# A change to a kernel

A Trainium2 kernel in Tile. Each change is traced through the code before it is run; then its result is given, and at the end why.

## The inputs

From the reference program:

~~~python
D_MODEL = 1024
BATCH = 1
SEQ = 512
DEPTH = 2
HEAD_DIM = 64
ROPE_THETA = 500000.0
ROPE_FRAC = 4
QBLK = 128
EPS = 1e-6
DIFF_HEADS = 4
DIFF_DC = HEAD_DIM // 2
DIFF_DV = HEAD_DIM
MLSTM_HEADS = 4
MLSTM_DQK = HEAD_DIM
MLSTM_DV = HEAD_DIM
MLSTM_CHUNK = 64
CONV_W = 4
SB_HEADS = 4
SB_D = HEAD_DIM
DSA_HEADS = 4
DSA_D = HEAD_DIM
IDX_HEADS = 8
IDX_D = 32
DSA_TOPK_MAX = 256
N_BRANCH = 4
BRANCH_W = 4 * HEAD_DIM
D_FF = 2816
N_IN = sum(w for _, w in IN_COLS)
kernel_name = "hybrid_gated_diff_mlstm_stickbreak_dsa"
_drawn_inputs = setup_inputs
def setup_inputs(seed: int = 0) -> dict:
    key = jax.random.key(seed)
    ks = jax.random.split(key, 24)
    nrm = lambda k, shape, s: jax.random.normal(k, shape, jnp.float32) * s
    gain = lambda k, shape: 1.0 + 0.01 * jax.random.normal(k, shape, jnp.float32)
    ml_w = 2 * MLSTM_HEADS * MLSTM_DQK
    i_bias = nrm(ks[10], (DEPTH, MLSTM_HEADS), 0.1)
    f_bias = jnp.linspace(3.0, 6.0, MLSTM_HEADS)[None, :] + nrm(ks[11], (DEPTH, MLSTM_HEADS), 0.1)
    positions = (jnp.arange(SEQ, dtype=jnp.int32)[None, :]
                 + jax.random.randint(ks[1], (BATCH, 1), 0, 1024, dtype=jnp.int32))
    return {
        "x": nrm(ks[0], (BATCH, SEQ, D_MODEL), 1.0),
        "positions": positions,
        "ffn1_norm": gain(ks[2], (DEPTH, D_MODEL)),
        "ffn1_w_gu": nrm(ks[3], (DEPTH, D_MODEL, 2 * D_FF), D_MODEL ** -0.5),
        "ffn1_w_down": nrm(ks[4], (DEPTH, D_FF, D_MODEL), D_FF ** -0.5),
        "mix_norm": gain(ks[5], (DEPTH, D_MODEL)),
        "w_in": nrm(ks[6], (DEPTH, D_MODEL, N_IN), D_MODEL ** -0.5),
        "diff_qk_norm": gain(ks[7], (DEPTH, 2, DIFF_DC)),
        "diff_lambda": nrm(ks[8], (DEPTH, 4, DIFF_DC), 0.1),
        "diff_head_norm": gain(ks[9], (DEPTH, DIFF_DV)),
        "ml_conv_w": nrm(ks[12], (DEPTH, CONV_W, ml_w), CONV_W ** -0.5),
        "ml_conv_b": nrm(ks[13], (DEPTH, ml_w), 0.01),
        "ml_gate_bias": jnp.stack([i_bias, f_bias], axis=1),
        "ml_head_norm": gain(ks[14], (DEPTH, MLSTM_DV)),
        "dsa_qk_norm": gain(ks[15], (DEPTH, 2, DSA_D)),
        "w_branch": nrm(ks[16], (DEPTH, N_BRANCH, BRANCH_W, D_MODEL), BRANCH_W ** -0.5),
        "w_out": nrm(ks[17], (DEPTH, D_MODEL, D_MODEL), D_MODEL ** -0.5),
        "ffn2_norm": gain(ks[18], (DEPTH, D_MODEL)),
        "ffn2_w_gu": nrm(ks[19], (DEPTH, D_MODEL, 2 * D_FF), D_MODEL ** -0.5),
        "ffn2_w_down": nrm(ks[20], (DEPTH, D_FF, D_MODEL), D_FF ** -0.5),
    }
def setup_inputs(seed=0):
    import zlib
    import numpy as np
    out = dict(_drawn_inputs(seed))
    spreads = {}
    factors = {'ffn1_norm': 6.032,
     'mix_norm': 3.633,
     'diff_qk_norm': 8.0,
     'diff_head_norm': 36.435,
     'ml_conv_b': 47.793,
     'ml_head_norm': 40.606,
     'dsa_qk_norm': 8.0,
     'ffn2_norm': 8.0}
    for name, (base, spread) in spreads.items():
        noise = np.random.default_rng([zlib.crc32(name.encode()), seed]).standard_normal(out[name].shape)
        drawn = base * np.exp(spread * noise) if base else spread * noise
        out[name] = __import__('jax').numpy.asarray(drawn.astype(out[name].dtype))
    for name, factor in factors.items():
        out[name] = (out[name] * factor).astype(out[name].dtype)
    return out
~~~

## The kernel

This version passes the check below. Parts that the changes do not touch are left out, as marked.

~~~python
import math
from collections import deque
from contextlib import ExitStack, nullcontext
from types import SimpleNamespace
import concourse.bass as bass
import concourse.tile as tile
from concourse import mybir
from concourse._compat import with_exitstack
F32 = mybir.dt.float32
FR = mybir.dt.float32r
BF = mybir.dt.bfloat16
I32 = mybir.dt.int32
AF = mybir.ActivationFunctionType
OP = mybir.AluOpType
AX = mybir.AxisListType
PSUM = bass.MemoryType.PSUM
P = 128
T = 512
NT = T // P
D = 1024
KD = D // P
DEPTH = 2
FF = 2816
FJ = FF // P
FPARTS = ((0, 8), (8, 16), (16, 22))
# ... lines 26 to 38 left out
NCONST = _off
NKEEP = CB["ones"][0]
COLS = ("inv32", "inv64", "sgn32", "sgn64", "rot32", "rot64", "nrot32", "nrot64", "eps", "half", "zero", "mone")
SB = {}
_off = 0
for _n, _w in (("n1", 8), ("nm", 8), ("n2", 8), ("dgq", 1), ("dgk", 1), ("dhg", 1), ("mhg", 1), ("sgq", 1),
               ("sgk", 1), ("cw", 16), ("cb", 4), ("gb", 8), ("lam", 128)):
    SB[_n] = (_off, _w)
    _off += _w
NSMALL = _off
A_TILES = ("sq0", "sk0", "sq1", "sk1", "ki", "iq0", "iq1", "fq0", "fk0", "fq1", "fk1", "dq0", "dq1", "kv",
           "mq0", "mq1", "mk0", "mk1", "mo0", "mo1")
AI = {n: i for i, n in enumerate(A_TILES)}
V_GROUPS = ("f", "s", "m")
IDX_US, SB_US, DIFF_US, ML_US, DSA_US = 1.89, 2.64, 3.5, 3.96, 4.46
FIRST_US, LAST_US, WEIGH_US, NORM_US, SPREAD_US, STACK_US = 7.92, 5.41, 3.0, 2.88, 9.2, 9.84
# ... lines 55 to 61 stand in the diff
def trunk_kernel(ctx, tc, xT, pos, consts, small, wgu1, wdn1, wgu2, wdn2, wia, wig, wiv, wbr, wout, out,
                 depth=DEPTH, stages=("ffn1", "mix", "ffn2"), dbg=None):
    nc = tc.nc
    cpool = ctx.enter_context(tc.tile_pool(name="const", bufs=1))
    spool = ctx.enter_context(tc.tile_pool(name="split", bufs=1))
    wpool = ctx.enter_context(tc.tile_pool(name="weights", bufs=1))
    gpool = ctx.enter_context(tc.tile_pool(name="gemm", bufs=GB, space=PSUM))
    V, S, PE, G = nc.vector, nc.scalar, nc.tensor, nc.gpsimd
    def f32(ap):
        return ap.bitcast(F32)
    def split(src, hi, lo, scale=None):
        if scale is None:
            S.activation(hi, src, AF.Copy)
            V.tensor_sub(lo, src, f32(hi))
        else:
            S.activation(hi, src, AF.Copy, scale=scale)
            V.scalar_tensor_tensor(lo, src, scale, f32(hi), op0=OP.mult, op1=OP.subtract)
    clock, issued = [0.0], deque()
    def mm(out, a, b, start, stop):
        ins = PE.matmul(out, a, b, start=start, stop=stop, skip_group_check=True)
        issued.append((clock[0], ins.ins))
        clock[0] += max(math.prod(b.shape[1:]) * (4 if b.dtype == F32 else 1), 256) / 2400
    def flip(out, a, p=0):
        n = p + a.shape[0]
        PE.transpose(out, a, C("ident")[p:n, p:n])
        clock[0] += 0.11
    def mm3(ps, ah, al, bh, bl, start, stop):
# ... lines 89 to 110 stand in the diff
    xh = [spool.tile([P, T], FR, name=f"xh{i}") for i in range(KD)]
    xl = [spool.tile([P, T], FR, name=f"xl{i}") for i in range(KD)]
    sms = []
    for l in range(depth):
        t = cpool.tile([P, NSMALL], F32, name=f"small{l}")
        sms.append(t)
    def C(name):
        o, w = CB[name]
# ... lines 119 to 122 left out
    def sm(l, name, i=None):
        o, w = SB[name]
        return sms[l][:, o:o + w] if i is None else sms[l][:, o + i:o + i + 1]
    def resident():
        pool = ExitStack()
        xp = pool.enter_context(tc.tile_pool(name="resid", bufs=1, side="right", reuse_waits="tile"))
        x[:] = [xp.tile([P, T], F32, name=f"x{i}") for i in range(KD)]
        return pool
    sums = {}
    def open_sums():
        sums["pool"] = ExitStack()
# ... lines 134 to 141 stand in the diff
    def rsqrt_columns(ps, n, v, y, t, eps=EPS):
        if isinstance(eps, float):
            V.tensor_scalar(v, ps[:, :n], eps, None, op0=OP.add)
        else:
            V.tensor_add(v, ps[:, :n], eps)
        V.tensor_scalar(y.bitcast(I32), v.bitcast(I32), -0.5, float(0x5F3759DF), op0=OP.mult, op1=OP.add)
        for c in (3.0, 12.0, 768.0):
            V.tensor_mul(t, v, y)
            V.tensor_mul(t, t, y)
            V.scalar_tensor_tensor(y, t, -c, y, op0=OP.add, op1=OP.mult)
    def rms_rows(psum):
        v, y, t = [cpool.tile([P, NT], F32, name="rms" + i) for i in "vyt"]
        ps = psum()
        for i in range(NT):
            mm(ps[:, i:i + 1], sums["sum"][:, i * P:(i + 1) * P], C("mean")[:, 0:1], i == 0, True)
        rsqrt_columns(ps, NT, v, y, t)
        r = cpool.tile([P, T], F32, name="rrow")
        spread(r.rearrange("p (t f) -> p t f", t=NT), y[:, :, None], P)
        yield
        ps = psum()
        for i in range(NT):
            flip(ps[:, i * P:(i + 1) * P], r[:, i * P:(i + 1) * P])
        S.activation(r, ps, AF.Copy, scale=-1 / 8192)
        yield r
# ... lines 166 to 179 stand in the diff
                hid = {}
                def hidden(j, pg, pu):
                    t = fp.tile([P, T], F32, name="t", bufs=2)
                    u = fp.tile([P, T], F32, name="u", bufs=2)
                    V.tensor_mul(t, pg, r)
                    S.activation(t, t, AF.Silu)
                    V.tensor_mul(u, pu, r)
                    V.tensor_mul(u, u, t)
                    hh = fp.tile([P, T], FR, name=f"hh{j - j0}")
                    hl = fp.tile([P, T], FR, name=f"hl{j - j0}")
                    split(u, hh, hl)
                    hid[j] = (hh, hl)
                if pi == 1 and wgu is wgu1 and l == 0:
                    setup()
                for j in range(j0, j1):
                    wg, wu = gu_tile(j, 0), gu_tile(j, 1)
                    pg = gpool.tile([P, T], F32, name="g")
                    pu = pp.tile([P, T], F32, name="u", bufs=2)
                    if j == 0:
                        for k in range(KD):
                            gu_mm(pg, wg, k, k == 0, k == KD - 1)
# ... lines 201 to 223 stand in the diff
                            nc.sync.dma_start(out[i * P:(i + 1) * P, :], x[i])
                        else:
# ... lines 226 to 231 stand in the diff
        pf = rp.tile([P, T], F32, name="pf")
        V.tensor_copy(pf, pi)
        for d in (32, 64):
            ang = rp.tile([P, T], F32, name="ang", bufs=2)
            V.tensor_scalar(ang, pf, col(f"inv{d}"), None, op0=OP.mult)
            k = rp.tile([P, T], F32, name="k", bufs=2)
            V.tensor_scalar(k, ang, 1.0 / (2.0 * math.pi), ROUND, op0=OP.mult, op1=OP.add)
            V.tensor_scalar(k, k, -ROUND, None, op0=OP.add)
            for part in TWO_PI:
                V.scalar_tensor_tensor(ang, k, -part, ang, op0=OP.mult, op1=OP.add)
            V.tensor_scalar(ang, ang, -math.pi, math.pi, op0=OP.max, op1=OP.min)
            V.tensor_scalar(k, ang, math.pi / 2, -2 * math.pi, op0=OP.is_gt, op1=OP.mult)
            V.scalar_tensor_tensor(k, ang, math.pi / 2, k, op0=OP.add, op1=OP.add)
            V.tensor_scalar(k, k, -math.pi, math.pi, op0=OP.max, op1=OP.min)
            c = cpool.tile([P, T], F32, name=f"cos{d}")
            s = cpool.tile([P, T], F32, name=f"sin{d}")
            S.activation(s, ang, AF.Sin)
            S.activation(c, k, AF.Sin)
            V.tensor_scalar(s, s, col(f"sgn{d}"), None, op0=OP.mult)
            V.tensor_scalar(c, c, col(f"rot{d}"), col(f"nrot{d}"), op0=OP.mult, op1=OP.add)
            cos[d], sin[d] = c, s
# ... lines 253 to 266 stand in the diff
                        if c:
                            normalize(k, y[4 + k % 4], gain(k), r)
                        elif k == 2:
                            rms = rms_rows(psT)
                            next(rms)
                        elif k == KD - 2:
                            r = next(rms)
                    for i in range(c, c + 2):
                        V.scalar_tensor_tensor(y[i], pss[i - c], 0.125 if A_TILES[i][:2] == "sq" else 1.0, r,
                                               op0=OP.mult, op1=OP.mult)
# ... lines 277 to 310 stand in the diff
            return ap[b * w:(b + 1) * w]
        def blk(i, n=P):
            return slice(i * P, i * P + n)
        tasks, units, done, unit, before = [], [], {}, [None], [None]
        issued.clear()
        live = {"z": 0, "a": 0, "o": 0, "ot": 0, "norm": 0}
        def spawn(gen, key=None):
            tasks.append(SimpleNamespace(due=clock[0], cond=None, gen=gen, key=key))
        def resume(task):
# ... lines 320 to 322 left out
            try:
                with tc.issue_after(before[0]) if before[0] else nullcontext():
                    w = next(task.gen)
            except StopIteration as e:
                tasks.remove(task)
                if task.key:
                    done[task.key] = e.value
# ... lines 330 to 334 left out
        def fill():
            if unit[0] is None:
                u = next((u for u in units if all(n in done for n in u.needs) and (not u.z or live["z"] < 3)), None)
                if u is None:
# ... lines 339 to 342 left out
            if next(unit[0], "end") == "end":
                unit[0] = None
            return True
        def run():
            while tasks or units or unit[0]:
                able = [t for t in tasks if t.cond is None or t.cond()]
                due = [t for t in able if t.due <= clock[0]]
                if due:
                    resume(min(due, key=lambda t: t.due))
                elif not fill():
                    resume(min(able, key=lambda t: t.due))
        def get(key):
            yield lambda: key in done
            return done[key]
        def need(name):
# ... lines 358 to 362 left out
            return (yield from get(name))
        def take(what, n):
            yield lambda: live[what] <= n - 1
            live[what] += 1
        def push(name, gen, needs=(), z=0):
            units.append(SimpleNamespace(name=name, gen=gen, needs=needs, z=z))
        def proj_steps(w, ps):
            for k in range(KD):
                mm3(ps, *w(k * P), xh[k], xl[k], k == 0, k == KD - 1)
# ... lines 372 to 378 stand in the diff
            func = func or (lambda z, ps: S.activation(z, ps, AF.Copy, scale=scale))
            with tc.high_priority(offset=EVPRI):
                rest = func(z, ps)
            if callable(rest):
                rest()
            if after:
                spawn(after(z), name)
            else:
                done[name] = z
        def push_proj(name, needs=(), dst=None, **kw):
            push(name, proj_unit(name, dst=dst, **kw), needs, int(dst is None))
        def v_unit(name):
            g = V_GROUPS.index(name)
            vt = mp.tile([P, NT, 4, 128], FR, name="vf" if name == "f" else "vh")
            vh, vl = vt[:, :, :, :64], vt[:, :, :, 64:]
            if name == "m":
                V.tensor_scalar(vl.rearrange("p t h c -> p (t h) c"),
                                f32(onesr[:, :64])[:, None, :].to_broadcast([P, 16, 64]), 1.0, None, op0=OP.mult)
# ... lines 397 to 403 stand in the diff
                    for t in range(NT):
                        o = pss[t // 2][:, 256 * (t % 2):256 * (t % 2) + 256]
                        mm(o, xh[k][:, blk(t)], hi, k == 0 and t % 2 == 0, False)
                        mm(o, xh[k][:, blk(t)], lo, False, False)
                        mm(o, xl[k][:, blk(t)], hi, False, k == KD - 1)
                    if k < KD - 1:
                        yield
            with tc.high_priority(offset=EVPRI):
                for i in range(2):
# ... lines 413 to 431 stand in the diff
                    mm3(ps, *bw((2 * (n % 2) + k) * P), *done["o_" + name][k], k == 0, k == 1)
# ... lines 433 to 440 stand in the diff
        def push_branch(name, pairs, *needs):
            for i in pairs:
                push(f"{name}{i}", branch_unit(name, i), ("o_" + name, *needs))
        def head_norm(z, w, g, n=P, eps=EPS, squares=None, wait=NORM_US):
            yield from take("norm", 2)
            t, nh = squares or tmp()[:n], n // w
            if squares is None:
                S.activation(t, z, AF.Square)
            yield wait
            ps = psT()
            for i in range(NT):
                mm(ps[:, i * nh:(i + 1) * nh], t[:, blk(i)], C(f"bo{w}")[:n, :n:w], i == 0, True)
            v, u, r = [mp.tile([P, NT * nh], F32, name="hn" + i, bufs=2) for i in "vur"]
# ... lines 454 to 457 left out
            ps = psT()
            for i in range(NT):
                flip(ps[:n, blk(i)], e[:, i * n:(i + 1) * n])
            V.scalar_tensor_tensor(z, z, g[:n], ps[:n], op0=OP.mult, op1=OP.mult)
            live["norm"] -= 1
        def rope(z, d, n=P):
            t, half = tmp()[:n], d // 8
            V.stream_shuffle(t, z, [i + half if i < half else i - half if i < 2 * half else i for i in range(32)])
            G.tensor_mul(z, z, cos[d][:n])
# ... lines 467 to 474 left out
        def hilo(z):
            h, lo = stk(), stk()
            split(z, h, lo)
            return h, lo
        def stack(h, lo, b, order):
            st = stk()
            for i, part in enumerate(order):
                nc.sync.dma_start(f32(st[32 * i:32 * i + 32, :]), f32((h, lo)[part][32 * b:32 * b + 32, :]))
            return st
        def both(z):
            st = [stk(), stk()]
            for i in range(2):
                S.activation(rows(st[i], i), rows(z, i), AF.Copy)
                V.tensor_sub(rows(st[i], 1 - i), rows(z, i), f32(rows(st[i], i)))
            return st
        def twice(z):
            out = []
            for st in hilo(z):
                o = stk()
# ... lines 494 to 496 left out
                out.append((st, o))
            return list(zip(*out))
        def halves(*names):
            parts = []
            for n, how in names:
                parts.append(how((yield from need(n))))
# ... lines 503 to 505 left out
            return parts
        def tanh_half(z, src):
            S.activation(z, src, AF.Tanh, scale=0.5)
            return z
        def silu_conv(ti):
            def func(c, ps):
                z = tmp()
                S.activation(z, ps, AF.Copy)
                S.activation(c, ps, AF.Identity, scale=sm(l, "cw", 4 * ti + 3), bias=sm(l, "cb", ti))
                def rest():
                    for s in range(1, 4):
                        V.scalar_tensor_tensor(c[:, s:], z[:, :T - s], sm(l, "cw", 4 * ti + 3 - s), c[:, s:],
                                               op0=OP.mult, op1=OP.add)
                    tanh_half(z, c)
                    V.scalar_tensor_tensor(c, z, 1.0, c, op0=OP.add, op1=OP.mult)
                return rest
            return func
        def exps(ps, n):
            mx = mp.tile([P, 2], F32, name="mx", bufs=4)
            V.reduce_max(mx[:, 0:1], ps[:, :n], axis=AX.X, negate=True)
            p = tmp("p", 3)
            S.activation(p[:, :n], ps[:, :n], AF.Exp, bias=mx[:, 0:1], accum_out=mx[:, 1:2])
# ... lines 528 to 530 left out
        def new_a():
            yield from take("a", 2)
            return mp.tile([P, 1280], F32, name="a", bufs=2)
        weighing = []
        def weigh(*args):
            me = object()
            weighing.append(me)
            spawn(weigh_steps(me, *args))
        def weigh_steps(me, a, v, h, finish):
            parts = {}
            def turn(j):
                n = T - j * P
                pt = psT()
                for t in range(j, NT):
                    flip(pt[:, blk(t - j)], a[:, aoff(t) + j * P:aoff(t) + j * P + P])
                ah, al = tmp("rh", 2, FR), tmp("rl", 2, FR)
                split(pt[:, :n], ah[:, :n], al[:, :n])
                parts[j] = ah[:, :n], al[:, :n]
            def add(j):
                mm(acc[:, j * P:], v[:, j, h], parts[j][0], j == 0, False)
                mm(acc[:64, j * P:], v[:, j, h, :64], parts[j][1], False, True)
            yield LAST_US
            yield lambda: weighing[0] is me
# ... lines 554 to 567 left out
            weighing.pop(0)
        def gather(ot, hh, acc):
            t = tmp()[:64]
            S.activation(t, acc[64:], AF.Copy)
            V.tensor_add(rows(ot, hh), acc[:64], t)
        def output(name, pr, ot, scale=None):
            yield from take("o", 2)
            oo = tmp("oh", 2, FR), tmp("ol", 2, FR)
            split(ot, *oo, scale)
# ... lines 577 to 579 left out
            outs.append(oo)
# ... lines 581 to 586 left out
        own = {"sq0", "sk0", "sq1", "sk1", "mq0"}
# ... lines 588 to 590 left out
        for n, s in (("dgq", 32 ** -0.5), ("dgk", 1.0), ("sgq", 0.125), ("sgk", 1.0), ("dhg", 1.0 - lam_init),
                     ("mhg", 0.5)):
            gains[n] = mp.tile([P, 1], F32, name=n)
            V.tensor_scalar(gains[n], sm(l, n), -s / 8192, None, op0=OP.mult)
        def sparse_kv(z):
            yield KV_US
            ps = psT()
            for t in range(NT):
                flip(ps[:, t * 64:t * 64 + 64], z[64:, blk(t)], 64)
            v = mp.tile([P, NT, 128], FR, name="dv")
            split(ps[:, :256].rearrange("p (t c) -> p t c", t=NT), v[:, :, :64], v[:, :, 64:])
            yield from head_norm(z[:64], 64, gains["sgk"], 64)
            k = rope(z[:64], 64, 64)
            kh, kl = stk(), stk()
            for i in (0, 64):
                S.activation(kh[i:i + 64], k, AF.Copy)
# ... lines 607 to 614 left out
        push_proj("ki", dst=y[4], after=lambda z: turned(z, 32))
        push_proj("iq0", dst=y[5], after=turned)
        push_proj("iq1", dst=y[6], after=turned)
        push_proj("mq0", dst=y[7], func=silu_conv(0))
        push("vf", v_unit("f"))
        for n, i in (("mk0", 2), ("mq1", 1), ("mk1", 3)):
            push_proj(n, func=silu_conv(i))
        push_branch("sb", (0,))
        push("vm", v_unit("m"), ("o_sb",))
        push_branch("sb", (1,))
# ... lines 625 to 644 left out
        def index_parts():
# ... lines 646 to 650 left out
            parts = []
# ... lines 652 to 661 left out
        def index():
            kst, parts, sts = yield from get("index_parts")
# ... lines 664 to 699 left out
        def gating():
# ... lines 701 to 744 left out
            for j in range(NT):
# ... lines 746 to 758 left out
                split(nm[:, :T - j * P], mst[i:i + 4, c], mst[i + 32:i + 36, c])
                yield GATE_US
            V.tensor_add(mrow, mrow, arow[1])
            S.activation(mrow, mrow, AF.Exp, scale=-1.0)
            V.tensor_scalar(est, f32(selr[:, 0]), 0.0, None, op0=OP.mult)
            split(mrow, est[0:4], est[32:36])
        def stick_breaking():
            spawn(halves(("sq0", both), ("sk0", twice)), "sb0")
            sv, _ = yield from need("vs")
            for pr in range(2):
                qs, ks = yield from get(f"sb{pr}")
                for hh in range(2):
# ... lines 771 to 773 left out
                    for t in range(NT):
                        n = P * (t + 1)
                        ps = psS()
# ... lines 777 to 783 left out
                        S.activation(b[:, :n - 1], th[:, 1:n], AF.Identity, bias=col("half"), scale=-0.5)
                        back = b[:, :n - 1][:, ::-1]
                        V.tensor_tensor_scan(back, back, back, 1.0, op0=OP.mult, op1=OP.bypass)
                        V.scalar_tensor_tensor(a[:, aoff(t):aoff(t) + n], th[:, :n], 1.0, b[:, :n], op0=OP.add,
                                               op1=OP.mult)
# ... lines 789 to 791 left out
                    weigh(a, sv, 2 * pr + hh, two_heads("sb", pr, hh, ot, 0.5))
        def two_heads(name, pr, hh, ot, scale=None):
            def finish(acc):
                gather(ot, hh, acc)
                if hh:
                    spawn(output(name, pr, ot, scale))
            return finish
        def stacks(h):
# ... lines 800 to 808 left out
        def differential():
            lamt = mp.tile([P, 4], F32, name="lamt")
            for i in range(2):
                t_ = mp.tile([P, 32], F32, name="lp", bufs=2)
                lp = sm(l, "lam")
                V.tensor_mul(t_, lp[:, 64 * i:64 * i + 32], lp[:, 64 * i + 32:64 * i + 64])
                V.reduce_sum(lamt[:, i:i + 1], t_, axis=AX.X)
            S.activation(lamt[:, :2], lamt[:, :2], AF.Exp)
            V.tensor_sub(lamt[:, 2:3], lamt[:, 1:2], lamt[:, 0:1])
            V.tensor_scalar(lamt[:, 2:3], lamt[:, 2:3], -lam_init, None, op0=OP.add)
            fv, _ = yield from need("vf")
            for h in range(4):
                pr, hh = divmod(h, 2)
                qs, ks = yield from get(f"stk{h}")
                if h < 3:
                    spawn(stacks(h + 1), f"stk{h + 1}")
                a = yield from new_a()
                if hh == 0:
                    epss = mp.tile([P, NT, 2], F32, name="epss", bufs=2)
                for t in range(NT):
                    n = P * (t + 1)
                    es = []
                    for c in range(2):
                        ps = psS()
                        mm(ps[:, :n], qs[c][:, blk(t)], ks[c][:, :n], True, True)
                        mm(ps[:, blk(t)], identb, mqk, False, True)
                        es.append(exps(ps, n))
                    (p0, s0), (p1, s1) = es
                    e = epss[:, t, hh:hh + 1]
                    V.tensor_scalar(e, s0, s0, EPS, op0=OP.mult, op1=OP.mult)
                    V.reciprocal(s1, s1)
                    V.tensor_scalar(s1, s1, s0, lamt[:, 2:3], op0=OP.mult, op1=OP.mult)
                    V.scalar_tensor_tensor(a[:, aoff(t):aoff(t) + n], p1[:, :n], s1, p0[:, :n], op0=OP.mult, op1=OP.add)
# ... lines 842 to 854 left out
        def mlstm():
            yield from get("gated")
            mv, mvl = yield from need("vm")
            yield lambda: not weighing
            for h in range(4):
                pr, hh = divmod(h, 2)
                if hh == 0:
                    qs, ks = yield from get(f"ml{pr}")
                    ot = yield from new_ot()
                    den = tmp("p", 3)
                else:
                    spawn(*((stacks(0), "stk0") if pr else (halves(("mq1", twice), ("mk1", both)), "ml1")))
                acc = psA()
                last = None
                for j in range(NT):
                    n = T - j * P
                    pm = psS()
# ... lines 872 to 875 left out
                    S.activation(dw[:, :n], pm[:, :n], AF.Exp, bias=ab[:, 0, j, h:h + 1])
                    ps = psS()
                    for part in range(2):
                        mm(ps[:, :n], ks[hh][:, blk(j)], qs[hh][part][:, j * P:], part == 0, part == 1)
                    V.scalar_tensor_tensor(dw[:, :n], ps[:, :n], 0.03125, dw[:, :n], op0=OP.mult, op1=OP.mult)
                    if last:
                        ml_add(acc, mv, mvl, h, *last)
                    last = j, tmp("rh", 2, FR), tmp("rl", 2, FR)
                    split(dw[:, :n], last[1][:, :n], last[2][:, :n])
                    yield ML_US
                ml_add(acc, mv, mvl, h, *last)
                S.activation(rows(ot, hh), acc[:64], AF.Copy)
                S.activation(rows(den, hh), acc[64:], AF.Abs)
                if hh:
                    spawn(ml_rest(pr, ot, den), f"mlo{pr}")
            yield from get("mlo1")
# ... lines 892 to 896 left out
        def ml_rest(pr, ot, den):
            yield DEN_US
            ps = psT()
# ... lines 900 to 902 left out
            S.activation(t, ot, AF.Square)
            S.activation(den, den, AF.Square, scale=EPS ** 0.5)
            V.tensor_add(t, t, den)
            done[f"den{pr}"] = True
            yield from head_norm(ot, 64, gains["mhg"], eps=0.0, squares=t, wait=REST_US)
            zo = yield from need(f"mo{pr}")
            V.scalar_tensor_tensor(ot, zo, 1.0, ot, op0=OP.add, op1=OP.mult)
            live["z"] -= 1
            yield from output("ml", pr, ot)
        def sparse():
            kh, kl, dv = yield from need("kv")
            spawn(halves(("dq0", both)), "dsa0")
            yield from get("selected")
            for h in range(4):
                pr, hh = divmod(h, 2)
                if hh == 0:
                    (qs,) = yield from get(f"dsa{pr}")
                elif pr == 0:
                    spawn(halves(("dq1", both)), "dsa1")
                a = yield from new_a()
                for t in range(NT):
                    n = P * (t + 1)
                    ps = psS()
# ... lines 926 to 930 left out
                    S.activation(a[:, aoff(t):aoff(t) + n], p[:, :n], AF.Copy, scale=rs)
# ... lines 932 to 934 left out
                weigh(a, dv, 0, two_heads("dsa", pr, hh, ot))
        def heads():
            yield from stick_breaking()
            yield from index()
            done["index"] = True
            spawn(select(), "selected")
            yield from mlstm()
            yield from differential()
# ... lines 943 to 948 stand in the diff
    def setup():
        with tc.tile_pool(name="rot", bufs=1, reuse_waits="tile") as rp:
            more = rp.tile([P, NCONST - NKEEP], F32, name="more")
            nc.sync.dma_start(more, consts[:, NKEEP:])
            def M(name):
                o, w = CB[name]
                return more[:, o - NKEEP:o - NKEEP + w]
            V.tensor_copy(identb, C("ident"))
            for dst, src in ((mqk, "m_qk"), (mkq, "m_kq"), (mstrict, "m_strict"), (onesr, "ones")):
                V.tensor_copy(dst, M(src))
            V.tensor_copy(selr, M("sel").rearrange("p (i c) -> p i c", i=2))
            V.tensor_copy(selpr, M("selp"))
            rotary(rp)
    first = {"ffn1": "n1", "mix": "nm", "ffn2": "n2"}
    seq = [(l, st) for l in range(depth) for st in stages]
    open_sums()
    xpool = resident()
    with tc.high_priority(offset=2 * WPRI):
        t = cpool.tile([1, 1], F32, name="warm")
        V.memset(t, 0.0)
# ... lines 969 to 985 stand in the diff
        def gain(i, nl=nl, ns=ns):
            return sm(nl, first[ns], i)
        if st == "mix":
            xpool = mix(l, xpool, lambda i: sm(l, first[st], i), gain, last)
        else:
            w = (wgu1, wdn1) if st == "ffn1" else (wgu2, wdn2)
            ffn(l, *w, gain, last, not last and ns == "mix")
    xpool.close()
    sums["pool"].close()
def pack_consts():
# ... lines 996 to 1021 left out
    for d in (32, 64):
        half = d // 8
        m = i % d
        inv = np.asarray(INV[half], f)
        cols[:, COLS.index(f"inv{d}")] = np.where(m < 2 * half, inv[m % half], 0.0)
        cols[:, COLS.index(f"sgn{d}")] = np.where(m < half, -1.0, np.where(m < 2 * half, 1.0, 0.0))
        cols[:, COLS.index(f"rot{d}")] = m < 2 * half
        cols[:, COLS.index(f"nrot{d}")] = m >= 2 * half
    cols[:, COLS.index("eps")] = EPS
    cols[:, COLS.index("half")] = 0.5
# ... lines 1032 to 1037 left out
def pack(inputs):
# ... lines 1039 to 1041 left out
    out = {"xT": a["x"][0].T, "pos": a["positions"].reshape(1, T).astype(np.int32), "consts": pack_consts()}
    sm = np.zeros((DEPTH, P, NSMALL), f)
    def put(name, arr):
        o, w = SB[name]
        sm[:, :, o:o + w] = arr
# ... lines 1047 to 1051 left out
    put("n1", feats(a["ffn1_norm"]))
# ... lines 1053 to 1064 left out
    out["small"] = sm
    for n in "12":
        w = a[f"ffn{n}_w_gu"].reshape(DEPTH, KD, P, 2, FJ, P)
        out[f"wgu{n}"] = w.transpose(0, 4, 3, 2, 1, 5).reshape(DEPTH, FJ, 2, P, KD * P)
        w = a[f"ffn{n}_w_down"].reshape(DEPTH, FJ, P, KD, P)
        out[f"wdn{n}"] = w.transpose(0, 3, 2, 1, 4).reshape(DEPTH, KD, P, FJ * P)
# ... lines 1071 to 1077 left out
    cols["ki"] = np.concatenate([cols[n] for n in ("ik", "iw", "mi", "mf")] + [cols["iq"][:, :, :80]], axis=2)
    cols["kv"] = np.concatenate([cols["dk"], cols["dv"]], axis=2)
    cols["mq"], cols["mk"] = cols["mqk"][:, :, :256], cols["mqk"][:, :, 256:]
    def ktiles(m):
        return m.reshape(DEPTH, KD, P, -1, P).transpose(0, 3, 2, 1, 4).reshape(DEPTH, -1, P, KD * P)
    def a_tile(n):
        return cols[n] if n in cols else cols[n[:-1]][:, :, int(n[-1]) * P:(int(n[-1]) + 1) * P]
    out["wia"] = ktiles(np.concatenate([a_tile(n) for n in A_TILES], axis=2))
    out["wig"] = ktiles(cols["gates"])
    def group(*names):
        m = np.concatenate([cols[n] for n in names], axis=2)
        return m.reshape(DEPTH, KD, P, -1).transpose(0, 2, 1, 3)
    out["wiv"] = np.stack([group(n + "v") for n in V_GROUPS], axis=1).reshape(DEPTH, 3, P, KD * 256)
    w = a["w_branch"].reshape(DEPTH, 4, 2, P, 2, 4, P)
    out["wbr"] = w.transpose(0, 1, 4, 3, 5, 2, 6).reshape(DEPTH, 4, 2, P, 1024)
    w = a["w_out"].reshape(DEPTH, KD, P, KD, P)
    out["wout"] = w.transpose(0, 3, 2, 1, 4).reshape(DEPTH, KD, P, KD * P)
    return {k: np.ascontiguousarray(v) for k, v in out.items()}
_ORDER = ["xT", "pos", "consts", "small", "wgu1", "wdn1", "wgu2", "wdn2", "wia", "wig", "wiv", "wbr", "wout"]
def kernel(**inputs):
# ... lines 1098 to 1103 left out
    for name in _ORDER:
        arr = packed[name]
        arrays[f"in_{name}_dram"] = arr
        args.append(nc.dram_tensor(f"in_{name}_dram", arr.shape, mybir.dt.from_np(arr.dtype),
                                   kind="ExternalInput").ap())
    args.append(nc.dram_tensor("out_0_dram", (D, T), F32, kind="ExternalOutput").ap())
# ... lines 1110 to 1113 left out
~~~

## The check

Each version is built for the chip and then run in the instruction-level simulator with its race detector on. The run must end, and the outputs must be finite and agree with the reference within bounds. A version can fail by a data race, a semaphore race, a deadlock, NaN or inf, wrong values, a read of memory that it has not written, or a refusal by the build. The simulator fills memory that was never written with NaN and refuses most reads of bytes that still belong to an earlier tile. Tile gives a tile its slot at its first write; tiles of one tag take their slots in the order in which the code first writes them, while other ready work may be reordered; a deadlock over slots is found when the kernel is built.

## Change 1, to the kernel above

~~~diff
--- before.py
+++ after.py
@@ -55,7 +55,7 @@
 GATE_US, SELECT_US, HALF_US, DEN_US, REST_US, KV_US, OUT_US = 0.7, 6.29, 6.75, 1.24, 8.76, 1.49, 1.0
 LEAD_US = 0.19
 WPRI, EVPRI = 400, 3000
-WBUFS, RAW, TMPS, STK = 5, 2, 4, 17
+WBUFS, RAW, TMPS, STK = 3, 2, 4, 16
 GB, SB_, TB, AB = 3, 2, 2, 1
 BRANCH = {"diff": 0, "ml": 1, "sb": 2, "dsa": 3}
 @with_exitstack
@@ -89,22 +89,60 @@
         mm(ps, ah, bh, start, False)
         mm(ps, ah, bl, False, False)
         mm(ps, al, bh, False, stop)
-    def weights(src, n):
-        parts = []
+    def getter(w):
+        return lambda c, n=P: (w[:, 0, c:c + n], w[:, 1, c:c + n])
+    def w_tile():
+        return wpool.tile([P, 2, 1024], FR, name="w", bufs=WBUFS)
+    def weights(src, n, key=None, c=0):
         with tc.high_priority(offset=WPRI):
+            if key in ready:
+                w = w_tile()
+                nc.sync.dma_start(f32(w[:, :, :n]), ready[key][:, :, c:c + n])
+                return getter(w)
             raw = wpool.tile([P, 1024], F32, name="w_raw", bufs=RAW)
             nc.sync.dma_start(raw[:, :n], src)
-            for c in range(0, n, 512):
-                e = min(c + 512, n)
-                hi = wpool.tile([P, 512], FR, name="w_hi", bufs=WBUFS)
-                lo = wpool.tile([P, 512], FR, name="w_lo", bufs=WBUFS)
-                S.activation(hi[:, :e - c], raw[:, c:e], AF.Copy)
-                V.tensor_sub(lo[:, :e - c], raw[:, c:e], f32(hi[:, :e - c]))
-                parts.append((hi, lo))
-        def get(c, n=P):
-            hi, lo = parts[c // 512]
-            return hi[:, c % 512:c % 512 + n], lo[:, c % 512:c % 512 + n]
-        return get
+            w = w_tile()
+            S.activation(w[:, 0, :n], raw[:, :n], AF.Copy)
+            V.tensor_sub(w[:, 1, :n], raw[:, :n], f32(w[:, 0, :n]))
+        return getter(w)
+    ready = {}
+    def ahead(l):
+        for i in range(4):
+            yield ("ia", l, i), wia[l, i]
+        for g, n in ((1, 1), (None, 0), (0, 1)):
+            if n:
+                for c in range(2):
+                    yield ("iv", l, g, c), wiv[l, g, :, c * 1024:(c + 1) * 1024]
+            else:
+                for n in ("ki", "iq0", "iq1", "mq0"):
+                    yield ("ia", l, AI[n]), wia[l, AI[n]]
+        for n in ("mk0", "mq1", "mk1"):
+            yield ("ia", l, AI[n]), wia[l, AI[n]]
+        for b in (BRANCH["sb"], BRANCH["ml"]):
+            for half in range(2):
+                yield ("br", l, b, half), wbr[l, b, half]
+                for i in range(4 * half, 4 * half + 4):
+                    yield ("ig", l, b * KD + i), wig[l, b * KD + i]
+            if b == BRANCH["sb"]:
+                for c in range(2):
+                    yield ("iv", l, 2, c), wiv[l, 2, :, c * 1024:(c + 1) * 1024]
+                for n in ("mo0", "fq0", "fk0", "mo1", "fq1", "fk1", "kv", "dq0", "dq1"):
+                    yield ("ia", l, AI[n]), wia[l, AI[n]]
+    def split_ahead(fp, l):
+        out = None
+        for key, src in ahead(l):
+            raw = fp.tile([P, 1024], F32, name="a_raw", bufs=2)
+            nc.sync.dma_start(raw, src)
+            w = fp.tile([P, 2, 1024], FR, name="a_w", bufs=2)
+            S.activation(w[:, 0], raw, AF.Copy)
+            V.tensor_sub(w[:, 1], raw, f32(w[:, 0]))
+            if out:
+                nc.sync.dma_start(ready[out[0]], f32(out[1]))
+            ready[key] = tc.dram_tile([P, 2, 1024], F32, name="_".join(map(str, key)))
+            out = key, w
+            yield
+        nc.sync.dma_start(ready[out[0]], f32(out[1]))
+        yield
     cst = cpool.tile([P, NKEEP], F32, name="cst")
     xd = tc.dram_tile([D, T], F32, name="xd")
     x = []
@@ -134,8 +172,9 @@
         p = sums["pool"].enter_context(tc.tile_pool(name="sums", bufs=1, side="right", reuse_waits="tile"))
         sums["sum"], sums["tmp"] = [p.tile([P, T], F32, name=f"rsum{i}") for i in range(2)]
     def epilogue(i, gain):
-        S.activation(xh[i], x[i], AF.Copy, scale=gain)
-        V.scalar_tensor_tensor(xl[i], x[i], gain, f32(xh[i]), op0=OP.mult, op1=OP.subtract)
+        split(x[i], xh[i], xl[i], gain)
+        squares(i)
+    def squares(i):
         S.activation(sums["tmp" if i else "sum"], x[i], AF.Square)
         if i:
             G.tensor_add(sums["sum"], sums["sum"], sums["tmp"])
@@ -166,14 +205,16 @@
     def spread(dst, src, n):
         S.activation(dst, src.to_broadcast([*src.shape[:-1], n]), AF.Copy)
     def normalize(i, z, gain, r):
-        G.tensor_mul(z, x[i], r)
-        split(z, xh[i], xl[i], gain)
+        V.scalar_tensor_tensor(z, x[i], gain, r, op0=OP.mult, op1=OP.mult)
+        split(z, xh[i], xl[i])
     def ffn(l, wgu, wdn, next_gain, last, spill):
         with (tc.tile_pool(name="ffn", bufs=1, reuse_waits="tile") as fp,
               tc.tile_pool(name="ffn_ps", bufs=1, space=PSUM, reuse_waits="tile") as pp):
             r = None
+            steps = split_ahead(fp, l) if wgu is wgu1 else iter(())
+            late = wgu is wgu1 and l == 0
             def gu_tile(j, g):
-                return weights(wgu[l, j, g], 1024)
+                return early.pop(0) if early else weights(wgu[l, j, g], 1024)
             def gu_mm(ps, w, k, start, stop):
                 mm3(ps, *w(k * P), xh[k], xl[k], start, stop)
             for pi, (j0, j1) in enumerate(FPARTS):
@@ -201,23 +242,37 @@
                             gu_mm(pu, wu, k, k == 0, k == KD - 1)
                         first = pg, pu
                         continue
+                    if j == 1:
+                        rms = rms_rows(lambda: pp.tile([P, T], F32, name="s", bufs=1))
                     for k in range(KD):
                         gu_mm(pg, wg, k, k == 0, k == KD - 1)
-                    if j == 1:
-                        rms = rms_rows(lambda: pp.tile([P, T], F32, name="s", bufs=1))
+                        if late and j == 2 and k == 2:
+                            r = next(rms)
+                            hidden(0, *first)
+                            hidden(1, *second)
+                    if j == 1 and not late:
                         next(rms)
                     for k in range(KD):
                         gu_mm(pu, wu, k, k == 0, k == KD - 1)
-                        if j == 1 and k == KD - 3:
+                        if j == 1 and late and k == 4:
+                            next(rms)
+                        if j == 1 and not late and k == KD - 3:
                             r = next(rms)
                             hidden(0, *first)
-                    hidden(j, pg, pu)
+                    if late and j == 1:
+                        second = pg, pu
+                    else:
+                        hidden(j, pg, pu)
+                    if j > 2:
+                        next(steps, None)
                 n = j1 - j0
                 for i in range(KD):
                     w = weights(wdn[l, i, :, j0 * P:j1 * P], n * P)
                     ps = pp.tile([P, T], F32, name="d", bufs=2)
                     for k in range(n):
                         mm3(ps, *w(k * P), *hid[j0 + k], k == 0, k == n - 1)
+                    for _ in range(2 if pi == len(FPARTS) - 1 and i % 2 == 0 else 1):
+                        next(steps, None)
                     V.scalar_tensor_tensor(x[i], ps, 0.5, x[i], op0=OP.mult, op1=OP.add)
                     if pi == len(FPARTS) - 1:
                         if last:
@@ -226,6 +281,8 @@
                             epilogue(i, next_gain(i))
                             if spill:
                                 nc.sync.dma_start(xd[i * P:(i + 1) * P, :], x[i])
+            for _ in steps:
+                pass
     def rotary(rp):
         pi = rp.tile([P, T], I32, name="pi")
         nc.sync.dma_start(pi, pos.to_broadcast([P, T]))
@@ -253,14 +310,16 @@
     cos, sin = {}, {}
     def mix(l, xpool, gain, next_gain, last):
         yp = tc.tile_pool(name="y", bufs=1, reuse_waits="tile")
-        with yp as yp:
+        with yp as yp, tc.tile_pool(name="stacks", bufs=1, reuse_waits="tile") as kp:
             y = [yp.tile([P, T], F32, name=f"y{i}") for i in range(KD)]
             with tc.tile_pool(name="mix_ps", bufs=1, space=PSUM, reuse_waits="tile") as pp:
                 def psT():
                     return pp.tile([P, T], F32, name="T", bufs=TB)
+                def psS():
+                    return pp.tile([P, T], F32, name="S", bufs=SB_)
                 for c in range(0, 4, 2):
-                    ws = [weights(wia[l, c + i], 1024) for i in range(2)]
-                    pss = [gpool.tile([P, T], F32, name="g") for i in range(2)]
+                    ws = [weights(wia[l, c + i], 1024, ("ia", l, c + i)) for i in range(2)]
+                    pss = [psS() if c else gpool.tile([P, T], F32, name="g") for i in range(2)]
                     for k in range(KD):
                         for w, ps in zip(ws, pss):
                             mm3(ps, *w(k * P), xh[k], xl[k], k == 0, k == KD - 1)
@@ -277,34 +336,34 @@
                 xpool.close()
                 sums["pool"].close()
                 with tc.tile_pool(name="mix", bufs=1, reuse_waits="tile") as mp:
-                    mixers(l, y, mp, pp, psT)
+                    ys = mixers(l, y, mp, kp, pp, psT, psS)
             open_sums()
             xpool = resident()
-            with tc.tile_pool(name="yo", bufs=1, reuse_waits="tile") as op_:
-                yh = [op_.tile([P, T], FR, name=f"yh{i}") for i in range(KD)]
-                yl = [op_.tile([P, T], FR, name=f"yl{i}") for i in range(KD)]
-                for i in range(KD):
-                    nc.sync.dma_start(x[i], xd[i * P:(i + 1) * P, :])
-                    split(y[i], yh[i], yl[i], 0.5)
-                for i in range(KD):
-                    w = weights(wout[l, i], 1024)
-                    ps = gpool.tile([P, T], F32, name="g")
-                    for k in range(KD):
-                        mm3(ps, *w(k * P), yh[k], yl[k], k == 0, k == KD - 1)
-                    V.tensor_add(x[i], ps, x[i])
-                    if last:
-                        nc.sync.dma_start(out[i * P:(i + 1) * P, :], x[i])
-                    else:
-                        epilogue(i, next_gain(i))
+            for i in range(KD):
+                nc.sync.dma_start(x[i], xd[i * P:(i + 1) * P, :])
+            jobs = [[i, weights(wout[l, i], 1024), gpool.tile([P, T], F32, name="g")] for i in range(2)]
+            steps = [(j, k) for j in jobs for k in range(KD - 2)] + [(j, k) for k in (KD - 2, KD - 1) for j in jobs]
+            def more():
+                yield from steps
+                for i in range(2, KD):
+                    j = i, weights(wout[l, i], 1024), gpool.tile([P, T], F32, name="g")
+                    yield from ((j, k) for k in range(KD))
+            for (i, w, ps), k in more():
+                mm3(ps, *w(k * P), *ys[k], k == 0, k == KD - 1)
+                if k < KD - 1:
+                    continue
+                V.tensor_add(x[i], ps, x[i])
+                if last:
+                    nc.sync.dma_start(out[i * P:(i + 1) * P, :], x[i])
+                else:
+                    epilogue(i, next_gain(i))
         return xpool
-    def mixers(l, y, mp, pp, psT):
+    def mixers(l, y, mp, kp, pp, psT, psS):
         lam_init = 0.8 - 0.6 * math.exp(-0.3 * l)
         def tmp(name="tmp", bufs=TMPS, dt=F32, n=T):
             return mp.tile([P, n], dt, name=name, bufs=bufs)
         def stk():
-            return mp.tile([P, T], FR, name="stk", bufs=STK)
-        def psS():
-            return pp.tile([P, T], F32, name="S", bufs=SB_)
+            return kp.tile([P, T], FR, name="stk", bufs=STK)
         def psA():
             return pp.tile([P, T], F32, name="A", bufs=AB)
         def rows(ap, b, w=64):
@@ -372,7 +431,7 @@
                 if k < KD - 1:
                     yield
         def proj_unit(name, scale=1.0, dst=None, after=None, func=None):
-            w = weights(wia[l, AI[name]], 1024)
+            w = weights(wia[l, AI[name]], 1024, ("ia", l, AI[name]))
             ps = gpool.tile([P, T], F32, name="g")
             yield from proj_steps(w, ps)
             z = tmp("z", 3) if dst is None else dst
@@ -397,7 +456,7 @@
                 vl = mp.tile([P, NT, 4, 64], FR, name="vl")
             pss = [gpool.tile([P, T], F32, name="g") for i in range(2)]
             for c in range(2):
-                w = weights(wiv[l, g, :, c * 1024:(c + 1) * 1024], 1024)
+                w = weights(wiv[l, g, :, c * 1024:(c + 1) * 1024], 1024, ("iv", l, g, c))
                 for kk in range(4):
                     k = 4 * c + kk
                     hi, lo = w(kk * 256, 256)
@@ -413,19 +472,20 @@
                     t2 = slice(2 * i, 2 * i + 2)
                     split(pss[i].rearrange("p (t h c) -> p t h c", t=2, h=4), vh[:, t2], vl[:, t2])
             done["v" + name] = vt, vl
-        started = []
+        started, ys = [], {}
         def branch_unit(name, pair):
             b = BRANCH[name]
             for i in (2 * pair, 2 * pair + 1):
                 half, n = divmod(i, 4)
-                w = weights(wig[l, b * KD + i], 1024)
+                w = weights(wig[l, b * KD + i], 1024, ("ig", l, b * KD + i))
                 ps = gpool.tile([P, T], F32, name="g")
                 yield from proj_steps(w, ps)
                 g = tmp("gate", 2)
                 with tc.high_priority(offset=EVPRI):
                     tanh_half(g, ps)
                 if n % 2 == 0:
-                    bw = weights(wbr[l, b, half, :, 512 * (n // 2):512 * (n // 2) + 512], 512)
+                    o = 512 * (n // 2)
+                    bw = weights(wbr[l, b, half, :, o:o + 512], 512, ("br", l, b, half), o)
                 yield
                 ps = gpool.tile([P, T], F32, name="g")
                 for k in range(2):
@@ -433,8 +493,11 @@
                 with tc.high_priority(offset=EVPRI):
                     V.scalar_tensor_tensor(g if i in started else y[i], g, 1.0, ps, op0=OP.add, op1=OP.mult)
                     if i in started:
-                        G.tensor_add(y[i], y[i], g)
+                        (V if b == BRANCH["dsa"] else G).tensor_add(y[i], y[i], g)
                 started.append(i)
+                if started.count(i) == len(BRANCH):
+                    ys[i] = stk(), stk()
+                    split(y[i], *ys[i], 0.5)
                 if i % 2 == 0:
                     yield
             live["o"] -= 0.5
@@ -943,6 +1006,7 @@
             yield from sparse()
         spawn(heads())
         run()
+        return ys
     identb, mqk, mkq, mstrict = [cpool.tile([P, P], BF, name=n) for n in ("identb", "mqk", "mkq", "mstrict")]
     onesr = cpool.tile([P, P], FR, name="onesr")
     selr, selpr = cpool.tile([P, 2, 512], FR, name="selr"), cpool.tile([P, 256], FR, name="selpr")
@@ -969,17 +1033,31 @@
         S.activation(t, t, AF.Silu)
         nc.sync.dma_start(sms[0], small[0])
         nc.sync.dma_start(x[0], xT[:P, :])
+        idle = xl[KD - 1].bitcast(BF)[:, :T]
+        V.memset(idle, 0.0)
+        ps = gpool.tile([P, T], F32, name="g")
+        for i in range(8):
+            PE.matmul(ps, idle[:, :P], idle, start=True, stop=True, skip_group_check=True)
+    ws = [w_tile() for g in range(2)]
+    with tc.tile_pool(name="first", bufs=1, reuse_waits="tile") as rp:
+        raws = [rp.tile([P, 1024], F32, name=f"raw{g}") for g in range(2)]
+        for i in range(KD):
+            if i:
+                nc.sync.dma_start(x[i], xT[i * P:(i + 1) * P, :])
+            if i % 2 == 0:
+                c = slice(i * P, i * P + 256)
+                for g in range(2):
+                    nc.sync.dma_start(raws[g][:, c], wgu1[0, 0, g, :, c])
+            split(x[i], xh[i], xl[i], sm(0, "n1", i))
+            if i % 2 == 0:
+                for w, raw in zip(ws, raws):
+                    split(raw[:, c], w[:, 0, c], w[:, 1, c])
     for i in range(KD):
-        if i:
-            nc.sync.dma_start(x[i], xT[i * P:(i + 1) * P, :])
-        epilogue(i, sm(0, first[stages[0]], i))
-        if stages[0] == "mix":
-            nc.sync.dma_start(xd[i * P:(i + 1) * P, :], x[i])
+        squares(i)
+    early = [getter(w) for w in ws]
     nc.sync.dma_start(cst, consts[:, :NKEEP])
     for l in range(1, depth):
         nc.sync.dma_start(sms[l], small[l])
-    if stages[0] == "mix":
-        setup()
     for si, (l, st) in enumerate(seq):
         last = si == len(seq) - 1
         nl, ns = (0, st) if last else seq[si + 1]
~~~

### Trace

1. The hunks in order.
 - Constants: `WBUFS` 5 to 3, `STK` 17 to 16.
 - `weights`: tags `w_hi`/`w_lo` become one tag `w` of [P, 2, 1024]. A key can select a DRAM copy in `ready`. `ahead` and `split_ahead` fill those copies through `a_raw` and `a_w`.
 - `epilogue` is divided, giving `squares(i)`.
 - `normalize`: GpSimd multiply replaced by a VectorE op that includes the gain.
 - `ffn`: `early` weights, `late` ordering of rms, `steps`.
 - `mix`: pool `stacks`, `psS` for c=2, `wout` reads `ys`, pool `yo` removed.
 - `branch_unit`: keyed weights, `ys` made from `stk`, VectorE add for dsa.
 - Prologue: idle matmuls, pool `first`, split gate/up weights.

2. Weight slots. A `w` tile is 2*1024*4 = 8192 bytes, three are 24576. How many are live? `gu_tile(j, 0), gu_tile(j, 1)` holds two. In `mix`, `ws` holds two. In `branch_unit`, i even holds `w`, then `bw`; i odd takes a new `w` while `bw` is still read, so two. `v_unit` reads c=0 completely before c=1. `jobs` holds two. Only `unit[0]` runs at a time. A third slot is always obtainable, and each waiting first write follows the last readers of the slot in code order.

3. Getter indices. For `wbr`, the DRAM read is `ready[key][:, :, c:c + n]` with c = 0 or 512, n = 512, landing in columns 0..511. The reader asks `(2 * (n % 2) + k) * P`, at most 384, ending at 512. For `iv`, kk=3 gives 768..1023. For `wdn`, n*P is 1024 or 768, and k stops at n-1. Unkeyed calls test `None in ready`, which is false. All bytes read are written.

4. `ready` contents. First trip of `split_ahead`: `out` is None, raw is loaded, `w` written, the DRAM tile created, yield. Second trip: the other `a_w` slot is written, then `nc.sync.dma_start(ready[out[0]], f32(out[1]))` stores the first. Third trip reuses slot 0 after that store. The last pair is stored after the loop. Could `mix` look up an entry not yet stored? `for _ in steps: pass` drains the generator inside `ffn`, before `mix`.
 The count is 4+2+4+2+3+10+2+9+10 = 46. The inner `for n in` overwrites n, but the outer tuple iteration is unaffected. Keys hold l and distinct indices (`ki` 4, `iq0` 5, `mq0` 14, `mk1` 17), so names are distinct. `iv` uses g=1, 0, 2, matching `V_GROUPS.index`. Same-queue DMAs are not ordered by the queue (the Trainium skill's DMA page), so the read back needs a semaphore wait. The DRAM tile is a tracked tile like `xd`, which already carries a store and a later load, so that wait is generated.

5. Rounding. Does a DMA into an FR tile deliver valid halves? The copy holds the hi and lo already written as FR by ScalarE and VectorE. Both sides are viewed as F32, so no cast is requested on the sync queue.

6. `normalize`. Before: z = x*r, then hi and lo of z*gain. Now z = x*gain*r, then hi and lo of z. Same value to rounding. The matmul on xh[k] for c=2 is issued before the overwrite, and its result is still scaled by r as before. Operands are SBUF on VectorE: legal.

7. `ffn` PSUM with `late`. Banks: g 3, u 2, s 1, d 2 = 8. j=0 takes g0,u0; j=1 takes g1,u1; j=2's `pg` takes g2. Does j=2's `pu` block? Its first write follows the whole `pg` loop, in which k==2 runs `hidden(0, *first)` and `hidden(1, *second)`, releasing both u banks. j=3's `pg` takes g0, free by then. The first `next(rms)` is at j=1, k=4; `r = next(rms)` at j=2, k=2, before any `hidden`. Tag `s` is read by `rsqrt_columns` before the flips write it anew. For l=1 or ffn2 the older order remains: next after `pg`, r at k=5, `hidden(0)`, then `hidden(1)`. `hid[0]` and `hid[1]` exist in each case. No cycle.

8. Prologue. `idle` covers the first 512 bf16 values of xl[7], and the memset writes them all. The matmuls read 128 and 512 columns of it into one bank, [128, 512] fp32. The bank is never read, and the next g user starts with start=True. Eight writes are all TensorE in program order. xl[7] is later overwritten by `split`, a tracked write after read. Raw columns come at i=0,2,4,6 in 256s: 1024 in total, each DMA'd before its split. `early.pop(0)` gives g=0 then g=1, in the order of `gu_tile`. `squares(i)` runs for all eight, i=0 writing "sum" first. `sms[0]` is loaded before `sm(0, "n1", i)` is used.

9. `mix` PSUM. g 3, T 2, S 2, A 1 = 8. c=2 puts its two accumulators in S while `rms_rows` used T at c=0. Both are read by the y writes before `mixers` asks for S.

10. `ys`. Eight indices need 16 `stk` slots, and STK is 16. Could another stack be live then? The fourth append for an i needs the dsa branch, which needs `o_dsa`, and that follows all sparse heads in code. Every earlier stack has had its last reader by then. `ys` lives in `kp`, which outlives `mp`; y[i] is complete at the split. In `more`, j0 and j1 run k 0..5, then k=6 and 7 in turn; each output gets start at k=0 and stop at k=7. i=2..7 follow. x[i] is reloaded from `xd` before the add. This closes on `started.count(i) == len(BRANCH)`.

11. Does 16 suffice for the earlier phases? Stick-breaking holds 2+4 per pair, 12 for two. The bodies of `stacks`, `turned` and several releases are left out, so the peak cannot be formed. Nothing printed forces a seventeenth live slot, but the question does not close fully.

12. The VectorE add for dsa: y[i] and g are both SBUF at partition 0, legal. The four additions keep their y[i] dependency; only the engine changes.

13. SBUF. In `ffn`: weights 8+24 = 32 KiB, xh/xl 32, t/u 8, hh/hl 32, `a_raw` 8, `a_w` 16, resid 16, sums 4: 148 KiB. The rotary pool is 12 plus roughly 7, and constants are about 20, giving about 188 of the 208 KiB in the Trainium skill's SBUF page.
 In the mixers phase the weights go from 28 to 32 KiB and the stacks from 34 to 32: net +2048 bytes. The printed tiles there already come near 200 KiB with constants estimated, and several are left out, so this total cannot be formed. It is the tightest place. After the mixers, y 16 and stacks 32 equal the older y plus yo total.

14. Weighing. Values, indices, PSUM slots and the DRAM round trip all close. The riskiest new access is the 16 slots of `ys`, closed by the count condition that waits for the dsa branch. What remains is the 2 KiB growth (build refusal) and the seventeenth slot (deadlock), neither shown by the printed lines. The forecast is that the version passes.

Verdict before the run: it passes the check (chance of passing: 77 in 100).

### Result

The version passed the check. It also gave the right result on a Trainium2 chip.

## Why change 1 passed

A near version produced NaN or inf:

~~~text
NonfiniteError: ig_0_12_2843 has 262144 nan elements, 100%
~~~

From that version to this one:

~~~diff
--- before.py
+++ after.py
@@ -272,5 +272,6 @@
                     for k in range(n):
                         mm3(ps, *w(k * P), *hid[j0 + k], k == 0, k == n - 1)
-                    next(steps, None)
+                    for _ in range(2 if pi == len(FPARTS) - 1 and i % 2 == 0 else 1):
+                        next(steps, None)
                     V.scalar_tensor_tensor(x[i], ps, 0.5, x[i], op0=OP.mult, op1=OP.add)
                     if pi == len(FPARTS) - 1:
@@ -281,4 +282,6 @@
                             if spill:
                                 nc.sync.dma_start(xd[i * P:(i + 1) * P, :], x[i])
+            for _ in steps:
+                pass
     def rotary(rp):
         pi = rp.tile([P, T], I32, name="pi")
~~~

`weights` reads `ready[key]` whenever the key exists, but `split_ahead` registers the key one trip before it issues `nc.sync.dma_start(ready[out[0]], f32(out[1]))`. The generator must therefore be resumed once more than it has tiles.

`ahead` gives 46 tiles, so the last store needs a 47th `next`. In the near version, `if j > 2` supplies 19 (j = 3 to 21) and the down projections 3 * 8 = 24, which makes 43. Tile 43 is `ig` with index 12: 15 tiles precede the `sb` branch, 10 belong to it, 11 follow, then come two `br` tiles and `ig` 8 to 12. Its DRAM tile exists and its key is in `ready`, but its store belongs to trip 44. The message names `ig_0_12`, and its 262144 elements are 128 * 2 * 1024, all NaN. Keys 44 to 46 are absent and take the ordinary raw path.

Here the last part resumes twice at its four even `i`, giving 47 resumptions, so every store is issued before `mix`. `for _ in steps: pass` then only ends the generator, and would cover any shortfall. The rule comes from the code and the message: a registered key must have its store issued before the lookup.

The trace in hindsight. The forecast was right. Step 4 decided it: it traced the store delayed by one trip, counted 46 tiles and closed on the drain. It did not count the resumptions; they are already 47, so either new line suffices by itself.

Step 12 is false: "The four additions keep their y[i] dependency". The first branch writes `y[i]` directly, so there are three additions.

Step 10's claim that every earlier stack is finished, and step 11, rest partly on left-out lines. Step 13's "about 20" for constants and "near 200 KiB" are estimates. The result settles the doubts of steps 11 and 13: the build found space and no slot deadlock.

To carry over. When a generator registers a DRAM copy one trip before it stores it, count its resumptions against its items plus one, or find the drain before the first lookup.
